# A change to a kernel

A Trainium2 kernel in raw Bass. Each change is traced through the code before it is run; then its result is given, and at the end why.

## The inputs

From the reference program:

~~~python
D_MODEL = 1024
BATCH = 1
SEQ = 256
DEPTH = 2
DEC_BATCH = 8
DEC_SEQ = 8
PAST_LEN = 1024
PAGE_SIZE = 128
N_MIXERS = 2
N_LAYERS_A = (DEPTH + 1) // 2
N_LAYERS_B = DEPTH // 2
H_A = 8
HD_A = 64
A_IN = 2 * H_A * HD_A + 2 * H_A * HD_A + H_A * 2 * HD_A
H_B = 16
KV_B = 4
HD_B = 64
H_I = 8
D_I = 64
IDX_ROT = D_I // 2
TOPK_MAX = 256
B_IN = H_B * HD_B + 2 * KV_B * HD_B + H_I * D_I + D_I + H_I
ROPE_THETA = 500000.0
ROT_FRAC = 4
N_EXPERTS = 16
N_GROUPS = 4
E_PER_GROUP = N_EXPERTS // N_GROUPS
TOP_K = 2
D_FF = 512
P_DIM = 256
ALPHA = (2 * DEPTH) ** 0.25
BETA = (8 * DEPTH) ** -0.25
LN_EPS = 1e-5
RMS_EPS = 1e-5
Q_BLOCK = 128
kernel_name = 'hybrid_diffattn_dsa_moe_step'
F32 = jnp.float32
~~~

The reference program's inputs, by name, type and shape:

~~~text
x_prompt: float32 [1, 256, 1024]
x_sample: float32 [8, 8, 1024]
cache_a_k: float32 [1, 80, 128, 16, 64]
cache_a_v: float32 [1, 80, 128, 8, 128]
cache_b_k: float32 [1, 80, 128, 4, 64]
cache_b_v: float32 [1, 80, 128, 4, 64]
cache_b_kidx: float32 [1, 80, 128, 64]
page_table: int32 [8, 8]
p_prompt: float32 [2, 1, 256, 256]
p_sample: float32 [2, 8, 8, 256]
a_w_in: float32 [1, 1024, 3072]
a_w_out: float32 [1, 1024, 1024]
a_lam_q1: float32 [1, 64]
a_lam_k1: float32 [1, 64]
a_lam_q2: float32 [1, 64]
a_lam_k2: float32 [1, 64]
a_subln: float32 [1, 128]
b_w_in: float32 [1, 1024, 2120]
b_w_out: float32 [1, 1024, 1024]
ln_g: float32 [2, 2, 1024]
ln_b: float32 [2, 2, 1024]
router_w: float32 [1024, 16]
router_b: float32 [16]
moe_w_gate: float32 [2, 16, 1024, 512]
moe_w_up: float32 [2, 16, 1024, 512]
moe_w_down: float32 [2, 16, 512, 1024]
ple_proj: float32 [2, 256, 1024]
ple_gate_w: float32 [2, 1024, 1024]
ple_gate_b: float32 [2, 1024]
~~~

## The kernel

This version passes the check below. Parts that the changes do not touch are left out, as marked.

~~~python
from contextlib import ExitStack
import numpy as np
import concourse.bass as bass
from concourse import mybir
F32 = mybir.dt.float32
I32 = mybir.dt.int32
U32 = mybir.dt.uint32
ALU = mybir.AluOpType
ACT = mybir.ActivationFunctionType
AX = mybir.AxisListType
D = 1024
P = 128
KD = D // P
SEQ = 256
DB, DQ = 8, 8
NS = DB * DQ
TOK = SEQ + NS
TILES = ((0, 128), (128, 128), (256, NS))
PAGE = 128
NPAGE = 8
PAST = PAGE * NPAGE
NK = PAST + NS
HA, HB, KVB, HI, HD = 8, 16, 4, 8, 64
NE, NG, EG, FF, PD = 16, 4, 4, 512, 256
FK = FF // P
A_IN = 3 * D
B_IN = HB * HD + 2 * KVB * HD + HI * HD + HD + HI
# ... lines 28 to 32 left out
IDX_SCALE = (HI ** -0.5) * (HD ** -0.5)
LAM_INIT = 0.2
OUT_GAIN = 1.0 - LAM_INIT
# ... lines 36 to 41 stand in the diff
TURNED = ({"tokens": 0, "keys": 6, "outputs": 12, "router": 16, "gate": 22},
          {"tokens": 0, "outputs": 6, "router": 10, "gate": 16})
SLOTS = 6
def const_layout():
    at, out = 0, {}
    for name, n in (("ident", 128), ("causal", 2 * 256), ("newmask", DB * NS), ("fold", 128), ("c0", 1), ("c1", 1),
                    ("eps", 1), ("cosA", 3 * 8), ("sinA", 3 * 8), ("cosI", 3 * 16), ("sinI", 3 * 16),
                    ("selnew", NS), ("expcode", NE), ("grpcode", NG), ("before", 128), ("ones", 128),
# ... lines 50 to 78 left out
    for name, half in (("A", 8), ("I", 16)):
# ... lines 80 to 97 left out
PER_LAYER = {
    "qkv_mm#": 18, "qkv_evac#": 18, "turn#_mm": 28, "turn#_evac": 28, "rotated#": 3, "out_mm#": 6, "out_evac#": 6,
    "ple_mm#": 6, "experts_used#": 3 * NE + 1, "pq#_mm": 8, "pq#_evac": 8, "pq#_zero": 1, "ps#_mm": 16, "pmask#": 16,
    "pmax#": 16, "pexp#": 16, "pw#": 16, "pat#_mm": 16, "pat#_evac": 16, "po#_mm": 16, "po#": 16,
    "so_t#_mm": 4, "so_t#_evac": 8,
    "router_landed#": 16, "logit_mm#": 1, "aff_ones#": 1, "aff#": 1, "acc_zero#": 1,
    "mask_ready#": 1, "pos_mm#": 1, "dispatch_ready#": 1, "sel_ready#": NE + 1, "rows_mm#": NE + 1,
# ... lines 105 to 111 stand in the diff
    "normed#0": 3, "normed#1": 3, "var#": 6, "std#": 6,
}
def stage_of(name):
    for n, ch in enumerate(name):
# ... lines 116 to 118 left out
class Stream:
    def __init__(self):
        self.items, self.landed, self.used, self.total = {}, [], [], [0] * SLOTS
    def add(self, name, used, dmas=1):
        n = len(self.landed)
        self.items[name] = n
# ... lines 125 to 133 left out
    for layer in range(2):
# ... lines 135 to 154 left out
def build(nc, x_prompt, x_sample, cache_a_k, cache_a_v, cache_b_k, cache_b_v, cache_b_kidx, page_table,
# ... lines 156 to 160 left out
    with ExitStack() as ctx:
# ... lines 162 to 164 left out
        def S(name):
            base = stage_of(name)[0]
            if base not in sems:
                sems[base] = ctx.enter_context(nc.semaphore(base))
            return sems[base]
        def at(name, value):
            base, layer = stage_of(name)
            return S(name), value + (PER_LAYER[base] if layer else 0)
        ring = sb("ring", [P, SLOTS, 4096])
        X = sb("X", [P, 3, D])
        XT = sb("XT", [P, KD, TOK])
        QKV = sb("QKV", [P, 3, A_IN])
# ... lines 177 to 188 left out
        PS = ctx.enter_context(nc.psum_tensor("PS", [P, 8, 512], F32))
        PSF = PS[:, :, :].rearrange("p b n -> p (b n)")
        def cst(name, rows=P):
# ... lines 192 to 201 left out
        PSM = (XTF[:, 1664:1920].rearrange("p (c k) -> p c k", c=2), XTF[:, 1920:2432].rearrange("p (c k) -> p c k", c=2))
# ... lines 203 to 228 left out
        STATS = small[:, 64:100].rearrange("p (t n) -> p t n", t=3)
        MV = small[:, 100:106].rearrange("p (t n) -> p t n", t=3)
# ... lines 231 to 234 left out
        QF = QKV[:, :, :].rearrange("p t n -> p (t n)")
        ACC = QF[:, 0:3072].rearrange("p (t n) -> p t n", t=3)
        MSG = QF[:, 4096:5120].rearrange("p (u n) -> p u n", u=2)
# ... lines 238 to 246 left out
        places = nc.dram_tensor("places", [NE * 128, D], F32).ap()
# ... lines 248 to 260 left out
        def token_rows(prompt, sample, t):
            t0, n = TILES[t]
# ... lines 263 to 265 left out
        def _(sp):
# ... lines 267 to 271 left out
            def columns(name, w, c0, c1, rows_together):
                view = w.rearrange("(p k) n -> p k n", k=KD) if rows_together else \
                    w.rearrange("(k p) n -> p k n", p=P)
                s = place(name)
                sp.dma_start(ring[:, s, 0:KD * (c1 - c0)].rearrange("p (k n) -> p k n", k=KD),
                             view[:, :, c0:c1]).then_inc(landed[s], 16)
# ... lines 278 to 310 left out
            for layer in range(2):
# ... lines 312 to 318 left out
                for j in range(6):
                    n = n0 + j - SLOTS
                    before = layer == 0 and n < 6
# ... lines 322 to 331 left out
                sp.wait_ge(*at(f"normed{layer}1", 1))
                columns(("ple_g", layer, 1), ple_gate_w[layer], 512, 1024, True)
                if layer == 0:
# ... lines 335 to 344 left out
                    for pr in range(4):
                        for what, cache in (("kb", cache_b_k), ("vb", cache_b_v)):
                            s = place((what, pr))
                            for bb in range(2):
                                for j in range(NPAGE):
                                    pg = page_id(2 * pr + bb, j)
                                    c0 = (bb * NPAGE + j) * KVB * HD
# ... lines 352 to 357 left out
        def _(pool):
# ... lines 359 to 372 left out
            for t, (t0, n) in enumerate(TILES):
                pool.wait_ge(*at("rotated0", t + 1))
                pool.dma_start(token_rows(nak_p[0, 0].rearrange("s h d -> s (h d)"),
                                          nak_s[0].rearrange("b q h d -> (b q) (h d)"), t),
                               QKV[0:n, t, D:2 * D]).then_inc(S("stored"), 16)
                pool.wait_ge(*at("qkv_evac0", 15 + t + 1))
                pool.dma_start(token_rows(nav_p[0, 0].rearrange("s h d -> s (h d)"),
                                          nav_s[0].rearrange("b q h d -> (b q) (h d)"), t),
                               QKV[0:n, t, 2 * D:3 * D]).then_inc(S("stored"), 16)
            for layer in range(2):
# ... lines 383 to 395 left out
                pool.wait_ge(*at(f"normed{layer}0", 3))
# ... lines 397 to 411 left out
                if layer == 0:
                    a, n = CONST["newmask"]
                    pool.dma_start(C[:, a:a + n], spread_c).then_inc(S("spread_landed"), 16)
                    for t, (t0, n) in enumerate(TILES):
                        pool.wait_ge(*at("rotated1", t + 1))
                        for o_p, o_s, c0, c1 in ((nbk_p, nbk_s, OFF_K, OFF_V), (nbv_p, nbv_s, OFF_V, OFF_QI)):
                            pool.dma_start(token_rows(o_p[0, 0].rearrange("s h d -> s (h d)"),
                                                      o_s[0].rearrange("b q h d -> (b q) (h d)"), t),
                                           QKV[0:n, t, c0:c1]).then_inc(S("stored"), 16)
                        pool.dma_start(token_rows(nbi_p[0, 0], nbi_s[0].rearrange("b q d -> (b q) d"), t),
                                       QKV[0:n, t, OFF_KI:OFF_WI]).then_inc(S("stored"), 16)
            pool.wait_ge(*at("gated1", 6))
            for t, (t0, n) in enumerate(TILES):
                pool.dma_start(token_rows(y_p[0], y_s.rearrange("b q d -> (b q) d"), t), X[0:n, t, :])\
                    .then_inc(S("stored"), 16)
            pool.wait_ge(*at("stored", 16 * (6 + 9 + 3)))
# ... lines 428 to 437 stand in the diff
                    if u >= len(banks):
                        pe.wait_ge(*at(f"turn{layer}_evac", first + u - len(banks) + 1))
                    for j in range(4):
                        ins = pe.transpose(PS[:, banks[u % len(banks)], j * 128:j * 128 + n], view(t, 4 * half + j)[0:n],
                                           ident[0:n, 0:n])
# ... lines 443 to 460 stand in the diff
            def query_chunk(tag, m, c0):
                if m >= 2:
                    pe.wait_ge(*at(tag + "_evac", m - 1))
                for t in range(2):
                    ins = pe.transpose(PS[:, m % 2, 128 * t:128 * t + 128], QKV[:, t, c0:c0 + 128], ident)
                ins.then_inc(S(tag + "_mm"), 1)
            def prompt_stages(layer, m):
# ... lines 468 to 476 left out
                def scores(qt):
                    if qt == 0:
                        pe.wait_ge(*at(f"pq{layer}_evac", m + 1))
# ... lines 480 to 487 left out
                def turn(qt):
# ... lines 489 to 498 left out
                def values(qt):
                    pe.wait_ge(*at(f"pat{layer}_evac", m * 2 + (qt + 1)))
# ... lines 501 to 507 left out
            transposed(0, "tokens", lambda t, k: stream_chunk(X, t, k), lambda t: pe.wait_ge(*at(f"x_landed{t}", 16)))
# ... lines 509 to 512 left out
            pe.wait_ge(*at("turn0_evac", TURNED[0]["keys"] + 6))
# ... lines 514 to 518 left out
            def page_turn(b, j):
                pe.wait_ge(k_landed[j], b * 16 + 16)
                for half, evac in enumerate(("kt_evac_act", "kt_evac_dve")):
                    pe.wait_ge(*at(evac, b * 8 + (j + 1)))
# ... lines 523 to 526 left out
            def page_scores(b, par, j):
                for evac in ("kt_evac_act", "kt_evac_dve"):
                    pe.wait_ge(*at(evac, b * 8 + (j + 3)))
# ... lines 530 to 538 left out
            def batch_a(b, par, i):
# ... lines 540 to 558 left out
                for u in range(3):
                    for j in range(4 * u, min(4 * u + 4, 9)):
                        keys = min(128, NK - 128 * j)
                        c0 = (j % 4) * 128
# ... lines 563 to 590 left out
            pe.wait_ge(*at("turn0_evac", TURNED[0]["outputs"] + 4))
            pe.wait_ge(*at("so_t0_evac", 8))
            project("out_mm0", [("a_out", j) for j in range(2)], [512] * 2, "out_evac0")
            def router(layer):
                pe.wait_ge(*at(f"out_evac{layer}", 6))
                transposed(layer, "router", lambda t, k: stream_chunk(X, t, k),
                           lambda t: pe.wait_ge(*at(f"normed{layer}0", t + 1)))
                pe.wait_ge(*at(f"router_landed{layer}", 16))
                for t, (t0, n) in enumerate(TILES):
                    pe.wait_ge(*at(f"turn{layer}_evac", TURNED[layer]["router"] + 2 * t + 2))
# ... lines 601 to 621 left out
            def experts(layer):
                most = pe.value_load(COUNT[0:1, NE:NE + 1], min_val=0, max_val=TOK)
                with pe.If(most > 128):
                    for name in ("rows_mm", "second_mm", "xe_mm", "sp_gate_up_mm", "sp_ht_mm", "sp_y_mm"):
                        pe.sem_inc(S(f"{name}{layer}"), PER_LAYER[name + "#"])
                    experts_dense(layer)
                with pe.Else():
                    for name in ("gate_up_mm", "ht_mm", "y_mm"):
                        pe.sem_inc(S(f"{name}{layer}"), PER_LAYER[name + "#"])
                    experts_sparse(layer)
                pe.nop()
            def experts_sparse(layer):
# ... lines 634 to 638 left out
                def rows(par, places, bank, release=False):
# ... lines 640 to 647 left out
                def turn(bank):
# ... lines 649 to 651 left out
                def expert(i, par, e, m):
                    p1 = 0 if m == 128 else 64
                    pe.wait_ge(*at(f"xe_evac{layer}", e + 1))
                    if m == 128:
                        rows(par, 64, 4).then_inc(S(f"second_mm{layer}"), 1)
                        pe.wait_ge(*at(f"second_evac{layer}", e * 2 + 1))
                        turn(5).then_inc(S(f"second_mm{layer}"), 1)
# ... lines 659 to 661 left out
                    wg = slot_of(i, 3 * par).rearrange("p (k n) -> p k n", k=KD)
# ... lines 663 to 671 left out
                    rows(1 - par, 0, 4, release=True).then_inc(S(f"rows_mm{layer}"), 1)
# ... lines 673 to 678 left out
                    turn(5).then_inc(S(f"xe_mm{layer}"), 1)
# ... lines 680 to 689 left out
                rows(0, 0, 4).then_inc(S(f"rows_mm{layer}"), 1)
                pe.wait_ge(*at(f"rows_evac{layer}", 1))
                turn(5).then_inc(S(f"xe_mm{layer}"), 1)
# ... lines 693 to 703 left out
            def experts_dense(layer):
# ... lines 705 to 709 left out
                def gate_up(i, u):
                    t, b0 = u % 3, 2 * (u % 2)
                    t0, n = TILES[t]
                    wg = slot_of(i, u // 3 * 3).rearrange("p (k n) -> p k n", k=KD)
                    wu = slot_of(i, u // 3 * 3 + 1).rearrange("p (k n) -> p k n", k=KD)
                    pe.wait_ge(*at(f"h_ready{layer}", i * 6 + (u + 1)))
                    for k in range(KD):
                        pe.matmul(PS[0:n, b0, :], XT[:, k, t0:t0 + n], wg[:, k, :], start=(k == 0), stop=(k == KD - 1))
                        p0 = 0 if t < 2 else NS
# ... lines 719 to 721 left out
                def down(i, u):
# ... lines 723 to 735 left out
                    for k in range(FK):
                        for half in range(2):
                            p0 = 0 if t < 2 or half == 0 else NS
# ... lines 739 to 751 left out
            def gated_input(layer):
# ... lines 753 to 755 left out
                for t, (t0, rows) in enumerate(TILES):
                    for j in range(2):
                        out = PS[0:rows, 2 * t + j, :] if t < 2 else PS[NS * j:NS * j + NS, 4, :]
                        for k in range(2):
# ... lines 760 to 768 stand in the diff
                    if t == 0:
# ... lines 770 to 789 stand in the diff
                for g in range(KVB):
                    ins = pe.transpose(PS[:, t, g * 128:g * 128 + n],
                                       QKV[0:n, t, DUP_K + g * 128:DUP_K + g * 128 + 128], ident[0:n, 0:n])
                ins.then_inc(S("bt_mm"), 1)
            for t, (t0, n) in enumerate(TILES):
                ins = pe.transpose(PS[:, 3, t0:t0 + n], QKV[0:n, t, DUP_I:DUP_I + 128], ident[0:n, 0:n])
            ins.then_inc(S("bt_mm"), 1)
            for bank, c0, n in ((4, OFF_K, 2), (5, 0, 8), (6, OFF_QI, 4)):
                for k in range(n):
                    ins = pe.transpose(PS[:, bank, k * NS:(k + 1) * NS],
                                       QKV[0:NS, 2, c0 + 128 * k:c0 + 128 * k + 128], ident[0:NS, 0:NS])
# ... lines 801 to 887 left out
            def batch_b(b):
# ... lines 889 to 924 left out
                for u in range(3):
                    for j in range(4 * u, min(4 * u + 4, 9)):
                        keys = min(128, NK - 128 * j)
                        c0 = (j % 4) * 128
# ... lines 929 to 959 left out
            pe.wait_ge(*at("turn1_evac", TURNED[1]["outputs"] + 4))
# ... lines 961 to 967 left out
        def _(act):
            def copy(dst, src, sem=None, scale=None):
                ins = act.activation(dst, src, ACT.Copy) if scale is None else \
                    act.activation(dst, src, ACT.Copy, scale=scale)
                if sem is not None:
                    ins.then_inc(S(sem), 1)
            def copy_transposed(layer, stage, dst, tiles=(0, 1, 2), scale=None, banks=(0, 1, 2, 3)):
                first = TURNED[layer][stage]
                for u in range(2 * len(tiles)):
                    t, half = tiles[u // 2], u % 2
                    t0, n = TILES[t]
                    act.wait_ge(*at(f"turn{layer}_mm", first + u + 1))
# ... lines 980 to 993 stand in the diff
                act.wait_ge(*at(tag + "_mm", m + 1))
                if m == 0:
                    act.wait_ge(*at(tag + "_zero", 1))
                for c in range(2):
                    copy(QZI[64 * c:64 * c + 64, m % 2, c, :], PS[64 * c:64 * c + 64, m % 2, 0:256],
                         tag + "_evac" if c else None)
            def prompt_stages(layer, m):
                def query():
                    act.wait_ge(*at(f"pq{layer}_mm", m + 1))
                    for c in range(2):
                        copy(QZ[64 * c:64 * c + 64, c, :], PS[64 * c:64 * c + 64, 7, 0:256],
                             f"pq{layer}_evac" if c else None)
# ... lines 1006 to 1064 left out
            def norm_root(layer, which):
                for t in range(3):
                    act.wait_ge(*at(f"var{layer}", 3 * which + t + 1))
                    act.activation(RSTD[:, t:t + 1], MV[:, t, 1:2], ACT.Sqrt, bias=cst("eps"), scale=1.0)\
                       .then_inc(S(f"std{layer}"), 1)
            def experts(layer):
                copy_transposed(layer, "router", XT)
                act.wait_ge(*at(f"logit_mm{layer}", 1))
                act.wait_ge(*at(f"aff_ones{layer}", 1))
                act.activation(G[:, 0, 0:32], PS[:, 4, 0:32], ACT.Sigmoid)
                act.activation(G[0:NS, 0, 32:48], PS[0:NS, 4, 32:48], ACT.Sigmoid).then_inc(S(f"aff{layer}"), 1)
                act.wait_ge(*at(f"pt_mm{layer}", 1))
                copy(PT, PS[:, 5:7, 0:TOK], f"pt_evac{layer}")
                act.wait_ge(*at(f"dispatch_ready{layer}", 1))
                most = act.value_load(COUNT[0:1, NE:NE + 1], min_val=0, max_val=TOK)
                with act.If(most > 128):
                    for name in ("rows_evac", "second_evac", "xe_evac", "sp_sig", "sp_ht_evac", "sp_y_act", "sp_y_a_stored", "sp_y_b_stored"):
                        act.sem_inc(S(f"{name}{layer}"), PER_LAYER[name + "#"])
                    experts_dense(layer)
                with act.Else():
                    for name in ("ht_evac", "sig"):
                        act.sem_inc(S(f"{name}{layer}"), PER_LAYER[name + "#"])
                    experts_sparse(layer)
                act.nop()
            def experts_sparse(layer):
# ... lines 1090 to 1092 left out
                def expert(i, par, e, m):
# ... lines 1094 to 1101 left out
                    act.activation(MSG[0:m, 0, :], PS[0:m, 0, :], ACT.Sigmoid).then_inc(S(f"sp_sig{layer}"), 1)
# ... lines 1103 to 1132 left out
            def experts_dense(layer):
                act.wait_ge(*at(f"acc_zero{layer}", 1))
                act.sem_inc(S(f"ht_evac{layer}"), 2)
                with act.Fori(0, NE // 2) as i:
                    for u in range(7):
                        if u < 6:
                            n = TILES[u % 3][1]
                            act.wait_ge(*at(f"gate_up_mm{layer}", i * 6 + (u + 1)))
                            act.activation(MSG[0:n, u % 2, :], PS[0:n, 2 * (u % 2), :], ACT.Sigmoid)\
                               .then_inc(S(f"sig{layer}"), 1)
                        if u >= 1:
                            v = u - 1
                            n = TILES[v % 3][1]
                            act.wait_ge(*at(f"ht_mm{layer}", i * 6 + (v + 1)))
# ... lines 1147 to 1153 stand in the diff
                    act.activation(MSG[0:n, u % 2, :], MSG[0:n, u % 2, :], ACT.Sigmoid).then_inc(S(f"gate_sig{layer}"), 1)
            norm_root(0, 0)
            experts(0)
# ... lines 1157 to 1163 stand in the diff
            act.wait_ge(*at("bt_mm", 4))
            copy(KT[:, 4, :], PS[:, 3, 0:TOK], "bt_evac_act")
            act.wait_ge(*at("bt_mm", 5))
            copy(KT[:, 5:7, 0:NS], PS[:, 4, 0:2 * NS].rearrange("p (c n) -> p c n", c=2), "bt_evac_act")
            act.wait_ge(*at("bt_mm", 8))
            act.wait_ge(*at("bt_evac_dve", 12))
            copy(WS, PS[:, 7, 0:4 * NS].rearrange("p (u n) -> p u n", u=4), "bt_evac_act")
# ... lines 1171 to 1247 left out
        def _(ve):
            chain = {"name": "vector_chain", "n": 0, "i": None, "per": 0}
            def link(ins):
                chain["n"] += 1
                ins.then_inc(S(chain["name"]), 1)
                ve.wait_ge(*at(chain["name"], chain["n"] if chain["i"] is None else
                               chain["i"] * chain["per"] + chain["n"]))
# ... lines 1255 to 1278 left out
            def prompt_stages(layer, m):
# ... lines 1280 to 1288 left out
                def weights(qt):
# ... lines 1290 to 1292 left out
                    p0, p1 = PSM[qt][:, 0, :], PSM[qt][:, 1, :]
                    if layer == 0:
                        link(ve.tensor_tensor(rc[:, 1:2], rc[:, 1:2], NLAM, ALU.mult))
                        link(ve.tensor_scalar(p0, p0, rc[:, 0:1], None, ALU.mult))
                        ve.scalar_tensor_tensor(p0, p1, rc[:, 1:2], p0, ALU.mult, ALU.add).then_inc(S("pw0"), 1)
                    else:
                        ve.tensor_scalar(p0, p0, rc[:, 0:1], None, ALU.mult)
                        ve.tensor_scalar(p1, p1, rc[:, 1:2], None, ALU.mult).then_inc(S("pw1"), 1)
# ... lines 1301 to 1313 left out
            ve.tensor_reduce(small[:, 6:8], l2, AX.X, ALU.add).then_inc(S("sums"), 1)
# ... lines 1315 to 1324 left out
            link(ve.scalar_tensor_tensor(SGN, cst("c1"), NLAM, cst("c0"), ALU.mult, ALU.add))
# ... lines 1326 to 1336 left out
            def batch_a(b, par):
# ... lines 1338 to 1342 left out
                ve.tensor_copy(PSM[0], QKV[:, 0:2, bass.ds(b * 128, 128)]).then_inc(S("qchunk"), 1)
# ... lines 1344 to 1374 left out
            for t in range(4):
                ve.wait_ge(*at("exp_or_root", t + 2))
                ve.tensor_reduce(RMS[:, 8 * t:8 * t + 8], SQUARES[t].rearrange("p (h d) -> p h d", h=8), AX.X, ALU.add)\
# ... lines 1378 to 1380 left out
            for t in range(4):
                o = (QKV[:, t, 0:D] if t < 2 else OR[:, D * (t - 2):D * (t - 1)]).rearrange("p (h d) -> p h d", h=8)
# ... lines 1383 to 1388 stand in the diff
                    ve.wait_ge(*at(f"out_mm{layer}", u + 1))
                    for p0, p1, c0, c1 in pieces(t, 512):
                        x = X[0:p1 - p0, t, 512 * j + c0:512 * j + c1]
                        ins = ve.scalar_tensor_tensor(x, x, ALPHA, PS[p0:p1, 4 + u % 4, 0:c1 - c0], ALU.mult, ALU.add)
                    ins.then_inc(S(f"out_evac{layer}"), 1)
# ... lines 1394 to 1411 stand in the diff
                        ve.wait_ge(*at(f"std{layer}", 3 * which + u))
                        link(ve.reciprocal(RSTD[:, t:t + 1], RSTD[:, t:t + 1]))
                        link(ve.tensor_scalar(x, x, MV[0:n, t, 0:1], RSTD[0:n, t:t + 1], ALU.subtract, ALU.mult))
                        ve.wait_ge(*at(f"norm_landed{layer}{which}", 32))
                        link(ve.tensor_tensor(x, x, GAIN[0:n], ALU.mult))
                        ve.tensor_tensor(x, x, SHIFT[0:n], ALU.add).then_inc(S(f"normed{layer}{which}"), 1)
                ve.wait_ge(*at(f"normed{layer}{which}", 3))
            def experts(layer):
# ... lines 1420 to 1462 left out
                t0, t1 = g3(1), g3(2)
# ... lines 1464 to 1482 left out
                with ve.If(most > 128):
                    for name in ("sel_ready", "sp_hidden", "sp_y_dve", "chain_sparse"):
                        ve.sem_inc(S(f"{name}{layer}"), PER_LAYER[name + "#"])
                    chain.update(name=f"chain_dense{layer}", n=0)
                    experts_dense(layer)
                    assert chain["n"] == PER_LAYER["chain_dense#"], chain
                with ve.Else():
                    for name in ("h_ready", "y_used", "chain_dense", "acc_zero"):
                        ve.sem_inc(S(f"{name}{layer}"), PER_LAYER[name + "#"])
                    chain.update(name=f"chain_sparse{layer}", n=0)
                    experts_sparse(layer)
# ... lines 1494 to 1500 stand in the diff
                                     WHERE[:, bass.ds(e * 3, 3)].unsqueeze(2).to_broadcast([P, 3, 128]),
                                     ALU.is_equal).then_inc(S(f"sel_ready{layer}"), 1)
                def expert(i, par, e, m):
                    p1 = 0 if m == 128 else 64
                    select(e + 1, 1 - par)
                    ve.wait_ge(*at(f"sp_sig{layer}", e + 1))
                    link(ve.tensor_tensor(MSG[0:m, 0, :], MSG[0:m, 0, :], PS[0:m, 0, :], ALU.mult))
                    ve.tensor_tensor(MH[0:m, 0, :], MSG[0:m, 0, :], PS[p1:p1 + m, 1, :], ALU.mult)\
# ... lines 1509 to 1511 left out
                    ve.tensor_copy(YS[par][0:m, 512:1024], PS[p1:p1 + m, 7, :]).then_inc(S(f"sp_y_dve{layer}"), 1)
# ... lines 1513 to 1524 left out
                            expert(i, par, e, 64)
                        ve.nop()
# ... lines 1527 to 1538 stand in the diff
                ve.sem_inc(S(f"h_ready{layer}"), 2)
                ve.sem_inc(S(f"y_used{layer}"), 1)
                with ve.Fori(0, NE // 2) as i:
                    loop(i, 6 + 4 + 2)
                    for u in range(7):
                        if u < 6:
                            t = u % 3
                            n = TILES[t][1]
                            p0 = 0 if t < 2 else NS
                            ve.wait_ge(*at(f"sig{layer}", i * 6 + (u + 1)))
                            sg, b0 = MSG[0:n, u % 2, :], 2 * (u % 2)
# ... lines 1550 to 1552 left out
                        if u >= 1:
                            v = u - 1
                            t = v % 3
                            n = TILES[t][1]
                            ve.wait_ge(*at(f"y_mm{layer}", i * 6 + (v + 1)))
                            comb = G[0:n, 10, bass.ds(i * 2 + (t * NE + v // 3), 1)]
                            for half in range(2):
                                p0 = 0 if t < 2 or half == 0 else NS
                                acc = ACC[0:n, t, 512 * half:512 * half + 512]
                                ins = ve.scalar_tensor_tensor(acc, PS[p0:p0 + n, 6 + half, :], comb, acc,
                                                              ALU.mult, ALU.add)
                                if half:
                                    ins.then_inc(S(f"y_used{layer}"), 1)
                                else:
# ... lines 1567 to 1575 stand in the diff
                for u in range(7):
                    if u < 6:
                        j, t = u // 3, u % 3
                        ve.wait_ge(*at(f"ple_mm{layer}", u + 1))
# ... lines 1580 to 1586 stand in the diff
                        v = u - 1
                        j, t = v // 3, v % 3
                        ve.wait_ge(*at(f"gate_sig{layer}", v + 1))
                        n = TILES[t][1]
                        pp = PS[0:n, 2 * t + j, :] if t < 2 else PS[NS * j:NS * j + NS, 4, :]
                        link(ve.tensor_tensor(MSG[0:n, v % 2, :], MSG[0:n, v % 2, :], pp, ALU.mult))
                        x = X[0:n, t, 512 * j:512 * j + 512]
                        ins = ve.tensor_tensor(x, x, MSG[0:n, v % 2, :], ALU.add)
# ... lines 1595 to 1601 stand in the diff
            ve.memset(QZI, 0.0).then_inc(S("pi_zero"), 1)
            for t, (t0, n) in enumerate(TILES):
                ve.wait_ge(*at("qkv_evac1", 6 + t + 1))
                rotate(t, 0, HB + KVB, 8, "cosA", "sinA", None)
                k = QKV[0:n, t, OFF_K:OFF_V].rearrange("p (g d) -> p g d", g=KVB)
                dk = QKV[0:n, t, DUP_K:DUP_K + 512].rearrange("p (g u d) -> p g u d", g=KVB, u=2)
                for u in range(2):
                    ve.tensor_copy(dk[:, :, u, :], k)
            for t, (t0, n) in enumerate(TILES):
                ve.wait_ge(*at("qkv_evac1", 12 + t + 1))
# ... lines 1612 to 1700 left out
            for b in range(DB):
# ... lines 1702 to 1707 left out
                link(ve.tensor_reduce(small[:, 4:5], PSF[:, 2048:2048 + NK], AX.X, ALU.max))
# ... lines 1709 to 1714 left out
                for j in range(4):
                    c0 = 256 + (j % 2) * 64
                    src = PS[32 * j:32 * j + 32, 6, c0:c0 + 64].unsqueeze(1).to_broadcast([32, 2, 64])
# ... lines 1718 to 1724 stand in the diff
        "b_w_in", "b_w_out", "ln_g", "ln_b", "router_w", "router_b", "moe_w_gate", "moe_w_up", "moe_w_down",
        "ple_proj", "ple_gate_w", "ple_gate_b"]
# ... lines 1727 to 1729 left out
def program(nc, shapes):
    args = [nc.dram_tensor(f"in_{n}", shapes[n][0], mybir.dt.from_np(shapes[n][1]), kind="ExternalInput").ap()
            for n in _INS + ["consts", "spread"]]
    outs = [nc.dram_tensor(f"out_{i}", shape, F32, kind="ExternalOutput").ap() for i, shape in enumerate(_OUTS)]
# ... lines 1734 to 1743 left out
~~~

## The check

Each version is built for the chip and then run in the instruction-level simulator with its race detector on. The run must end, and the outputs must be finite and agree with the reference within bounds. A version can fail by a data race, a semaphore race, a deadlock, NaN or inf, wrong values, a read of memory that it has not written, or a refusal by the build. The simulator fills memory that was never written with NaN and refuses most reads of bytes that still belong to an earlier tile.

## Change 1, to the kernel above

~~~diff
--- before.py
+++ after.py
@@ -36,6 +36,8 @@
 BIG = 1e30
 NEG, PICKED = -2e38, -3e38
 EXPERT_USED = (3, 3, 4)
+GATE_BANK = (7, 5, 6)
+PROJECT_BANK_B = (7, 5, 6, 4)
 INDEX_BANK = (2, 3, 4, 7)
 AT_BANK = (7, 0, 1)
 AT_BANK_B = (0, 1, 4)
@@ -105,7 +107,7 @@
     "rows_evac#": NE + 1, "second_mm#": 2 * NE, "second_evac#": 2 * NE,
     "xe_mm#": NE + 1, "xe_evac#": NE + 1, "sp_gate_up_mm#": NE, "sp_sig#": NE, "sp_hidden#": NE, "sp_ht_mm#": NE,
     "sp_ht_evac#": NE, "sp_y_mm#": NE, "sp_y_act#": NE + 1, "sp_y_dve#": NE + 1, "sp_y_a_stored#": 8 * NE + 16, "sp_y_b_stored#": 8 * NE + 16,
-    "chain_sparse#": NE + 9, "chain_dense#": 12 * NE // 2 + 3,
+    "chain_sparse#": NE + 21, "chain_dense#": 12 * NE // 2 + 15,
     "h_ready#": 3 * NE + 2, "gate_up_mm#": 3 * NE, "ht_mm#": 3 * NE, "ht_evac#": 3 * NE + 2, "y_mm#": 3 * NE,
     "y_used#": 3 * NE + 1, "sig#": 3 * NE, "p_landed#": 48, "pt_mm#": 1, "pt_evac#": 1, "pp_mm#": 1,
     "gated#": 6, "gate_b_landed#": 16, "gate_biased#": 6, "gate_sig#": 6, "norm_landed#0": 32, "norm_landed#1": 32,
@@ -428,10 +430,10 @@
         @block.tensor
         def _(pe):
             pe.wait_ge(*at("ident_landed", 16))
-            def transposed(layer, stage, view, ready, tiles=(0, 1, 2), banks=(0, 1, 2, 3)):
+            def transposed(layer, stage, view, ready, tiles=(0, 1, 2), banks=(0, 1, 2, 3), done=0):
                 first = TURNED[layer][stage]
-                for u in range(2 * len(tiles)):
-                    t, half = tiles[u // 2], u % 2
+                for u in range(done, done + 2 * len(tiles)):
+                    t, half = tiles[(u - done) // 2], u % 2
                     n = TILES[t][1]
                     if half == 0:
                         ready(t)
@@ -443,18 +445,20 @@
                     ins.then_inc(S(f"turn{layer}_mm"), 1)
             def stream_chunk(a, t, k, kd=KD):
                 return a[:, t, :].rearrange("p (f k) -> p k f", k=kd)[:, k, :]
-            def project(tag, items, widths, evac):
+            def project(tag, items, widths, evac, before=lambda t: None, banks=(4, 5, 6, 7)):
                 u = 0
                 for name, w in zip(items, widths):
                     n, s = item(name)
                     pe.wait_ge(landed[s], stream.landed[n])
                     wt = ring[:, s, 0:KD * w].rearrange("p (k n) -> p k n", k=KD)
                     for t, (t0, rows) in enumerate(TILES):
+                        if u < 3:
+                            before(t)
                         if u >= 4:
                             pe.wait_ge(*at(evac, u - 3))
                         for k in range(KD):
                             for p0, p1, c0, c1 in pieces(t, w):
-                                ins = pe.matmul(PS[p0:p1, 4 + u % 4, 0:c1 - c0], XT[:, k, t0:t0 + rows],
+                                ins = pe.matmul(PS[p0:p1, banks[u % 4], 0:c1 - c0], XT[:, k, t0:t0 + rows],
                                                 wt[:, k, c0:c1], start=(k == 0), stop=(k == KD - 1))
                         ins.then_inc(S(tag), 1)
                         u += 1
@@ -760,9 +764,11 @@
                             ins = pe.matmul(out, PT[:, k, t0:t0 + rows], wp[:, k, 512 * j:512 * j + 512],
                                             start=(k == 0), stop=(k == 1))
                 ins.then_inc(S(f"pp_mm{layer}"), 1)
-                transposed(layer, "gate", lambda t, k: stream_chunk(X, t, k),
-                           lambda t: pe.wait_ge(*at(f"normed{layer}1", t + 1)), banks=(5, 6, 7))
-                pe.wait_ge(*at(f"turn{layer}_evac", TURNED[layer]["gate"] + 6))
+                def turn_tiles(tiles):
+                    transposed(layer, "gate", lambda t, k: stream_chunk(X, t, k),
+                               lambda t: pe.wait_ge(*at(f"normed{layer}1", t + 1)), tiles, (5, 6), 2 * tiles[0])
+                    pe.wait_ge(*at(f"turn{layer}_evac", TURNED[layer]["gate"] + 2 * tiles[-1] + 2))
+                turn_tiles((0,))
                 for u in range(6):
                     j, t = u // 3, u % 3
                     t0, rows = TILES[t]
@@ -770,20 +776,25 @@
                         ng, sg = item(("ple_g", layer, j))
                         pe.wait_ge(landed[sg], stream.landed[ng])
                         wg = ring[:, sg, :].rearrange("p (k n) -> p k n", k=KD)
+                    if u == 1:
+                        turn_tiles((1, 2))
                     if u >= 3:
                         pe.wait_ge(*at(f"gated{layer}", u - 2))
                     for k in range(KD):
                         for p0, p1, c0, c1 in pieces(t, 512):
-                            ins = pe.matmul(PS[p0:p1, 5 + u % 3, 0:c1 - c0], XT[:, k, t0:t0 + rows], wg[:, k, c0:c1],
+                            ins = pe.matmul(PS[p0:p1, GATE_BANK[u % 3], 0:c1 - c0], XT[:, k, t0:t0 + rows], wg[:, k, c0:c1],
                                             start=(k == 0), stop=(k == KD - 1))
                     ins.then_inc(S(f"ple_mm{layer}"), 1)
             router(0)
             positions(0)
             experts(0)
             gated_input(0)
-            transposed(1, "tokens", lambda t, k: stream_chunk(X, t, k), lambda t: pe.wait_ge(*at("gated0", 4 + t)))
-            pe.wait_ge(*at("turn1_evac", 6))
-            project("qkv_mm1", [("b_in", j) for j in range(5)], [512] * 4 + [B_IN - 2048], "qkv_evac1")
+            def turn_tile(t):
+                transposed(1, "tokens", lambda t, k: stream_chunk(X, t, k),
+                           lambda t: pe.wait_ge(*at("gated0", 4 + t)), (t,), done=2 * t)
+                pe.wait_ge(*at("turn1_evac", 2 * t + 2))
+            project("qkv_mm1", [("b_in", j) for j in range(5)], [512] * 4 + [B_IN - 2048], "qkv_evac1",
+                    turn_tile, PROJECT_BANK_B)
             pe.wait_ge(*at("qkv_evac1", 15))
             for t, (t0, n) in enumerate(TILES):
                 pe.wait_ge(*at("doubled", t + 1))
@@ -980,14 +991,14 @@
                     copy(dst[:, 4 * half:4 * half + 4, t0:t0 + n],
                          PS[:, banks[u % len(banks)], :].rearrange("p (j c) -> p j c", j=4)[:, :, 0:n],
                          f"turn{layer}_evac", scale)
-            def copy_projection(tag, evac, widths):
+            def copy_projection(tag, evac, widths, banks=(4, 5, 6, 7)):
                 u = 0
                 for j, w in enumerate(widths):
                     for t in range(3):
                         act.wait_ge(*at(tag, u + 1))
                         for n, (p0, p1, c0, c1) in enumerate(pieces(t, w)):
                             last = n == len(pieces(t, w)) - 1
-                            copy(QKV[0:p1 - p0, t, 512 * j + c0:512 * j + c1], PS[p0:p1, 4 + u % 4, 0:c1 - c0],
+                            copy(QKV[0:p1 - p0, t, 512 * j + c0:512 * j + c1], PS[p0:p1, banks[u % 4], 0:c1 - c0],
                                  evac if last else None)
                         u += 1
             def copy_query_chunk(tag, m):
@@ -1147,7 +1158,7 @@
                             copy(MHT[:, v % 2, :, 0:n], PS[:, 4 + v % 2, :].rearrange("p (k c) -> p k c", k=FK)[:, :, 0:n],
                                  f"ht_evac{layer}")
             def gated_input(layer):
-                copy_transposed(layer, "gate", XT, banks=(5, 6, 7))
+                copy_transposed(layer, "gate", XT, banks=(5, 6))
                 for u in range(6):
                     n = TILES[u % 3][1]
                     act.wait_ge(*at(f"gate_biased{layer}", u + 1))
@@ -1157,7 +1168,7 @@
             norm_root(0, 1)
             gated_input(0)
             copy_transposed(1, "tokens", XT)
-            copy_projection("qkv_mm1", "qkv_evac1", [512] * 4 + [B_IN - 2048])
+            copy_projection("qkv_mm1", "qkv_evac1", [512] * 4 + [B_IN - 2048], PROJECT_BANK_B)
             for t, (t0, n) in enumerate(TILES):
                 act.wait_ge(*at("bt_mm", t + 1))
                 copy(KT[:, 0:4, t0:t0 + n], PS[:, t, :].rearrange("p (g c) -> p g c", g=4)[:, :, 0:n], "bt_evac_act")
@@ -1383,6 +1394,12 @@
                 ve.tensor_tensor(o, o, RMS[:, 8 * t:8 * t + 8].unsqueeze(2).to_broadcast([P, 8, 128]), ALU.mult)\
                   .then_inc(S("or_normed"), 1)
             ve.wait_ge(*at("or_normed", 4))
+            def moments(layer, t):
+                n = TILES[t][1]
+                for half in range(2):
+                    ins = ve.bn_stats(STATS[0:n, t, 6 * half:6 * half + 6], X[0:n, t, 512 * half:512 * half + 512])
+                link(ins)
+                ve.bn_aggr(MV[0:n, t, :], STATS[0:n, t, :]).then_inc(S(f"var{layer}"), 1)
             def residual(layer):
                 def part(j, t):
                     u = 3 * j + t
@@ -1394,18 +1411,14 @@
                 def tile(t):
                     part(1, t)
                     ve.wait_ge(*at(f"out_evac{layer}", t + 4))
+                    moments(layer, t)
                 for t in range(3):
                     part(0, t)
                 return tile
             def norm(layer, which, prepare):
                 for u in range(4):
                     if u < 3:
-                        t, n = u, TILES[u][1]
-                        prepare(t)
-                        for half in range(2):
-                            ins = ve.bn_stats(STATS[0:n, t, 6 * half:6 * half + 6], X[0:n, t, 512 * half:512 * half + 512])
-                        link(ins)
-                        ve.bn_aggr(MV[0:n, t, :], STATS[0:n, t, :]).then_inc(S(f"var{layer}"), 1)
+                        prepare(u)
                     if u >= 1:
                         t, n = u - 1, TILES[u - 1][1]
                         x = X[0:n, t, :]
@@ -1494,7 +1507,6 @@
                     assert chain["n"] == PER_LAYER["chain_sparse#"], chain
                 chain.update(outer)
                 ve.nop()
-                return lambda t: None
             def experts_sparse(layer):
                 def select(e, par):
                     ve.tensor_tensor(SEL[:, par], cst("place").unsqueeze(1).to_broadcast([P, 3, 128]),
@@ -1527,12 +1539,15 @@
                 loop_end(NE // 2)
                 for t, (t0, n) in enumerate(TILES):
                     link(ve.tensor_scalar(X[0:n, t, :], X[0:n, t, :], ALPHA, None, ALU.mult))
-                for t, (t0, n) in enumerate(TILES):
+                def combine(t):
+                    n = TILES[t][1]
                     x = X[0:n, t, :]
                     ve.wait_ge(*at(f"tile{t}_moved{layer}", 32))
                     for rank in range(2):
                         link(ve.scalar_tensor_tensor(x, YG[0:n, rank, t, :], GATES[0:n, rank, t:t + 1], x,
                                                      ALU.mult, ALU.add))
+                    moments(layer, t)
+                norm(layer, 1, combine)
             def experts_dense(layer):
                 ve.memset(ACC, 0.0).then_inc(S(f"acc_zero{layer}"), 1)
                 ve.wait_ge(*at(f"acc_zero{layer}", 1))
@@ -1567,9 +1582,12 @@
                                     link(ins)
                 loop_end(NE // 2)
                 ve.wait_ge(*at(f"y_used{layer}", 3 * NE + 1))
-                for t, (t0, n) in enumerate(TILES):
+                def combine(t):
+                    n = TILES[t][1]
                     x = X[0:n, t, :]
                     link(ve.scalar_tensor_tensor(x, x, ALPHA, ACC[0:n, t, :], ALU.mult, ALU.add))
+                    moments(layer, t)
+                norm(layer, 1, combine)
             def gated_input(layer):
                 ve.wait_ge(*at(f"gate_b_landed{layer}", 16))
                 ve.wait_ge(*at(f"pp_mm{layer}", 1))
@@ -1580,7 +1598,7 @@
                         if u >= 2:
                             ve.wait_ge(*at(f"gated{layer}", u - 1))
                         for n, (p0, p1, c0, c1) in enumerate(pieces(t, 512)):
-                            ins = ve.tensor_tensor(MSG[0:p1 - p0, u % 2, c0:c1], PS[p0:p1, 5 + u % 3, 0:c1 - c0],
+                            ins = ve.tensor_tensor(MSG[0:p1 - p0, u % 2, c0:c1], PS[p0:p1, GATE_BANK[u % 3], 0:c1 - c0],
                                                    GATE_BIAS[0:p1 - p0, 512 * j + c0:512 * j + c1], ALU.add)
                         ins.then_inc(S(f"gate_biased{layer}"), 1)
                     if u >= 1:
@@ -1595,7 +1613,7 @@
                         ins.then_inc(S(f"gated{layer}"), 1)
                 ve.wait_ge(*at(f"gated{layer}", 6))
             norm(0, 0, residual(0))
-            norm(0, 1, experts(0))
+            experts(0)
             gated_input(0)
             ve.memset(QB[:, 0:1792], 0.0).then_inc(S("qb_zero"), 1)
             ve.memset(OR[:, 0:NK], 0.0).then_inc(S("or_zero"), 1)
@@ -1718,7 +1736,7 @@
                     ve.tensor_scalar(OB[32 * j:32 * j + 32, b, :, :], src, RC[32 * j:32 * j + 32, 0:1], None, ALU.mult)\
                       .then_inc(S("ob"), 1)
             norm(1, 0, residual(1))
-            norm(1, 1, experts(1))
+            experts(1)
             gated_input(1)
 _INS = ["x_prompt", "x_sample", "cache_a_k", "cache_a_v", "cache_b_k", "cache_b_v", "cache_b_kidx", "page_table",
         "p_prompt", "p_sample", "a_w_in", "a_w_out", "a_lam_q1", "a_lam_k1", "a_lam_q2", "a_lam_k2", "a_subln",
~~~

### Trace

1. Diff in order.
- Adds GATE_BANK (7,5,6) and PROJECT_BANK_B (7,5,6,4).
- PER_LAYER: chain_sparse becomes NE+21, chain_dense 96+15.
- PE `transposed` gains `done`, which shifts u, bank and tile index.
- PE `project` gains `before` and `banks`.
- PE gate: tile 0 is turned first, tiles 1 and 2 before u=1, in banks 5 and 6; matmuls use GATE_BANK.
- PE layer 1: each tile is turned inside `project`.
- ScalarE: matching bank lists for gate turns and projection copies.
- VectorE: `moments` is split out, and `norm(layer, 1, combine)` moves inside both expert branches; touches X, STATS, MV, RSTD, var, std, normed.
- VectorE gate reads use GATE_BANK; the callers call `experts(layer)` directly.

2. Are the chain totals right? Sparse: NE links in the loop, 3 ALPHA scalings, 6 in `combine` give NE+9. `moments` adds 1 per tile, 3 in all. `norm` adds reciprocal, tensor_scalar and the GAIN multiply, 9 in all. NE+21 agrees with the assertion. Dense: 12 per trip over 8 trips is 96, plus 3 combines, 3 moments, 9 norm links: 111 = 96+15. The untaken branch adds the same constant, so layer 1 bases stay right. The outer chain name returns through `chain.update(outer)`.

3. Can the norm inside the If hang? VectorE needs std from ScalarE. ScalarE runs `norm_root(0, 1)` after leaving its own expert branch, and needs only var 4, 5, 6. VectorE order is combine(0), moments(0), combine(1), moments(1), wait std 4, norm tile 0, combine(2), moments(2), wait std 5, and so on. var 4 precedes the wait for std 4, and var 5 precedes std 5. Nothing printed in the ScalarE branch waits on normed. `tile2_moved` depends on the expert row stores, not on normed in any printed line. No cycle appears.

4. Are the statistics read after the values land? `combine` ends with a `link`, so X is complete before bn_stats. The second bn_stats is linked before bn_aggr, as VectorE needs a wait for a same-engine read-after-write (the Trainium skill's "VectorE: DVE Perf Modes"). In `residual`, `ve.wait_ge(*at(f"out_evac{layer}", t + 4))` stands before `moments`.

5. Gate turns. tiles=(0,), done=0: u=0,1, banks 5,6. tiles=(1,2), done=2: u=2,3,4,5, tiles 1,1,2,2, banks 5,6,5,6. At u=2 the wait is evac first+1; at u=5 it is first+4. ScalarE walks u=0..5 with `banks[u % 2]`, the same banks. The closing waits are evac 2 and evac 6. Halves remain u % 2 because done is even.

6. Gate matmul u=0 goes to bank 7. Its earlier occupant is the expert output half read by VectorE. PE is past normed 1, which follows the VectorE expert loop in both branches, and dense also waits y_used 3*NE+1. u=1 takes bank 5 only after evac 6, and u=2 bank 6 likewise. u=3 returns to bank 7 after gated 1, which follows gate_biased 1. u=4 and u=5 use banks 5 and 6 after gated 2 and 3. VectorE indexes the same tuple. The pp results lie in banks 0 to 4, disjoint. Banks 5 and 6 from the sparse branch were also read by ScalarE, but normed 1 needs std 4, issued after ScalarE's expert reads.

7. While PE reads XT tile 0 for u=0, ScalarE may write XT tiles 1 and 2: disjoint columns 0:128 against 128:320. Every matmul of tiles 1 and 2 comes after evac 6.

8. Normalising tile 0 now comes before combine(2). Could ScalarE fill XT while combine(2) still reads YG, GATES or ACC? ScalarE passes `norm_root` for all three tiles first; its last wait is var 6, after moments(2), hence after combine(2). Thus no XT write overlaps a combine. ACC is QF[0:3072], not written then. MSG is first rewritten by VectorE's own gate code.

9. One consumer is sensitive to this order: `sp.wait_ge(*at(f"normed{layer}1", 1))` before loading ("ple_g", layer, 1) into the ring. Formerly normed 1 followed all three combines; now combine(2) may still run. Does combine(2) read ring bytes? X, GATES and ACC give no sign of it; the place of YG is in omitted lines. YG is 2*3*1024 = 6144 floats, more than one 4096-float slot and more than XT's 2560. As for expert weights in that slot, normed 1 still follows the last expert's output, so they are consumed. The YG part stays open, resting on a line not shown.

10. Layer 1 turns. Tile 0: u=0,1, banks 0,1 after gated 4. gated order is v=0..5 over (j,t), with pp banks 0,2,4,1,3,4. After gated 4, banks 0,2,1 are consumed. Tile 1: banks 2,3 after gated 5, when bank 3 is consumed. Tile 2: u=4,5 in banks 0,1 after evac 1 and 2. These waits are sound, and each tile's XT copy is awaited by evac 2t+2.

11. Projection banks. u=0 in bank 7: gate u=3 was its last user, and gated 4 covers it. u=1 in bank 5: gate u=4, covered by gated 5. u=2 in bank 6: gate u=5, gated 6. u=3 in bank 4: last pp read v=5, gated 6. u=4 returns to bank 7 after evac 1. ScalarE is given PROJECT_BANK_B also.

12. Can ScalarE's projection copies overwrite MSG (QF 4096:5120, within QKV tile 1) or the gate bias? ScalarE first finishes all gate sigmoids, waiting gate_biased 6, then all six turn copies; the sixth needs turn 6, behind gated 6. Only then does it copy qkv. All gate buffers are dead. Does this order stall PE? PE waits for projection evac first at u=4, after all turns are issued. No hang.

13. Names and defaults: layer 0 `project` calls keep banks (4,5,6,7) and a no-op `before`. `moments` and `norm` are defined before use; the removed returned lambda has no caller left. New operands have the old shapes and engines.

14. Weighing: counts, banks and waits all agree. The riskiest new access is combine(2) beside transfers and turns released by normed 1. ScalarE's wait for var 6 closes the XT side; the ring side hangs on where YG lies. Were it in that slot, a data race would be the first failure. The forecast is a pass.

Verdict before the run: it passes the check (chance of passing: 76 in 100).

### Result

The version passed the check.

## Why change 1 passed

A near version failed with a data race:

~~~text
PsumBankConflict: PSUM bank conflict (core 0): PE WRITE(PS) and the earlier DVE READ(PS) both use PSUM bank 4, partitions 64-95, and nothing orders them: the earlier instruction is DVE instruction #490 and engine PE is only synchronized with DVE instructions through #487.
Prior Instruction I-9897 : DVE TensorTensor wait:S[gate_sig#]>=6 out=[dt.float32@QKV_set+4608:[[9216, 64], [1, 512]]] in=[dt.float32@QKV_set+4608:[[9216, 64], [1, 512]], dt.float32@PS_set+264192:[[4096, 64], [1, 512]]] op=AluOpType.mult  update:S[vector_chain]++1
[cut]
~~~

From that version to this one (the hunks that bear on the fault; 10 others are left out):

~~~diff
--- before.py
+++ after.py
@@ -38,4 +38,5 @@
 EXPERT_USED = (3, 3, 4)
 GATE_BANK = (7, 5, 6)
+PROJECT_BANK_B = (7, 5, 6, 4)
 INDEX_BANK = (2, 3, 4, 7)
 AT_BANK = (7, 0, 1)
@@ -445,5 +446,5 @@
             def stream_chunk(a, t, k, kd=KD):
                 return a[:, t, :].rearrange("p (f k) -> p k f", k=kd)[:, k, :]
-            def project(tag, items, widths, evac, before=lambda t: None):
+            def project(tag, items, widths, evac, before=lambda t: None, banks=(4, 5, 6, 7)):
                 u = 0
                 for name, w in zip(items, widths):
@@ -458,5 +459,5 @@
                         for k in range(KD):
                             for p0, p1, c0, c1 in pieces(t, w):
-                                ins = pe.matmul(PS[p0:p1, 4 + u % 4, 0:c1 - c0], XT[:, k, t0:t0 + rows],
+                                ins = pe.matmul(PS[p0:p1, banks[u % 4], 0:c1 - c0], XT[:, k, t0:t0 + rows],
                                                 wt[:, k, c0:c1], start=(k == 0), stop=(k == KD - 1))
                         ins.then_inc(S(tag), 1)
@@ -794,5 +795,5 @@
                 pe.wait_ge(*at("turn1_evac", 2 * t + 2))
             project("qkv_mm1", [("b_in", j) for j in range(5)], [512] * 4 + [B_IN - 2048], "qkv_evac1",
-                    turn_tile)
+                    turn_tile, PROJECT_BANK_B)
             pe.wait_ge(*at("qkv_evac1", 15))
             for t, (t0, n) in enumerate(TILES):
@@ -991,5 +992,5 @@
                          PS[:, banks[u % len(banks)], :].rearrange("p (j c) -> p j c", j=4)[:, :, 0:n],
                          f"turn{layer}_evac", scale)
-            def copy_projection(tag, evac, widths):
+            def copy_projection(tag, evac, widths, banks=(4, 5, 6, 7)):
                 u = 0
                 for j, w in enumerate(widths):
@@ -998,5 +999,5 @@
                         for n, (p0, p1, c0, c1) in enumerate(pieces(t, w)):
                             last = n == len(pieces(t, w)) - 1
-                            copy(QKV[0:p1 - p0, t, 512 * j + c0:512 * j + c1], PS[p0:p1, 4 + u % 4, 0:c1 - c0],
+                            copy(QKV[0:p1 - p0, t, 512 * j + c0:512 * j + c1], PS[p0:p1, banks[u % 4], 0:c1 - c0],
                                  evac if last else None)
                         u += 1
@@ -1168,5 +1169,5 @@
             gated_input(0)
             copy_transposed(1, "tokens", XT)
-            copy_projection("qkv_mm1", "qkv_evac1", [512] * 4 + [B_IN - 2048])
+            copy_projection("qkv_mm1", "qkv_evac1", [512] * 4 + [B_IN - 2048], PROJECT_BANK_B)
             for t, (t0, n) in enumerate(TILES):
                 act.wait_ge(*at("bt_mm", t + 1))
~~~

The easiest place to break was the first trip of layer 1's `project`. `turn_tile(0)` lets it begin after `pe.wait_ge(*at("gated0", 4 + t))` with t=0, so gated 4, while VectorE still has v=4 and v=5 of the gate to do. For v=5 (j=1, t=2), VectorE reads `PS[NS * j:NS * j + NS, 4, :]`, which is bank 4 from partition 64.

The near version wrote `PS[p0:p1, 4 + u % 4, ...]`, so u=0 took bank 4 with gated 4 only. Its message names that read: `wait:S[gate_sig#]>=6`, offset 264192 = 64*4096 + 4*512, instruction #490, with PE synchronized only through #487.

`PROJECT_BANK_B = (7, 5, 6, 4)` moves bank 4 to u=3, after `turn_tile(2)` has waited for gated 6. Bank 7 at u=0 was last read by gate trip 3, bank 5 at u=1 by trip 4, and bank 6 at u=2 by trip 5; gated 4, 5 and 6 cover them. ScalarE's `copy_projection` receives the same tuple.

The rule comes from the message, and the PSUM skill page agrees: two engines on one bank and quadrant must be ordered.

Change 1 also restructures the norm. The message says nothing against that part, and its counts close in the code.

On a chip. No chip run of this version is shown, and a pass in the simulator leaves that open.

The trace in hindsight. The forecast was right. Step 11 decided it: "u=3 in bank 4: last pp read v=5, gated 6", the access that raced in the near version at u=0. Step 10's bank order 0,2,4,1,3,4 recounts correctly.

One sentence of step 7 is false, without harm to the forecast: ScalarE cannot write XT tiles 1 and 2 while PE reads tile 0 for u=0. `turn_tiles((1, 2))` is issued after the matmuls of u=0, PE completes its matmuls in program order, and `copy_transposed` waits for those turns. Step 2's totals recount to NE+21 and 111.

Step 9 left open where YG lies, in lines not shown; the pass settles for this simulator run that no race was reported there, without showing the address. Step 3's absence of a cycle and step 6's sparse-branch reads by ScalarE also leaned on left-out lines; the run ended without either fault.

To carry over. When a stage is started per tile instead of after all tiles, list for each PSUM bank the last read of the previous stage and the trip that first rewrites it, and check that the wait passed by that trip covers that read; order the banks so that the one freed last is rewritten last.
